# A change to a kernel

A Trainium2 kernel in Tile for eight cores. Each change is traced through the code before it is run; then its result is given, and at the end why.

## The inputs

From the reference program:

~~~python
D_MODEL = 2048
BATCH = 1
SEQ = 256
DEPTH = 1
GRID_W = 64
HEAD_DIM = 128
NA_HEADS = 4
NA_WIN_R = 8
NA_WIN_C = 16
DA_HEADS = 4
DA_QK_DIM = 64
DA_V_DIM = 2 * DA_QK_DIM
DA_BLOCK = 128
GDN_HEADS = 8
GDN_DK = 128
GDN_DV = 128
GDN_CONV = 5
GDN_CHUNK = 64
N_BRANCHES = 3
FFN_HIDDEN = (((8 * D_MODEL + 2) // 3 + 255) // 256) * 256
RMS_EPS = 1e-6
NA_W = NA_HEADS * HEAD_DIM
DA_QK_W = DA_HEADS * 2 * DA_QK_DIM
DA_V_W = DA_HEADS * DA_V_DIM
GDN_K_W = GDN_HEADS * GDN_DK
GDN_V_W = GDN_HEADS * GDN_DV
GDN_CONV_CH = 2 * GDN_K_W + GDN_V_W
IN_SIZES = (NA_W, NA_W, NA_W, DA_QK_W, DA_QK_W, DA_V_W, GDN_K_W, GDN_K_W, GDN_V_W, GDN_V_W, 2 * GDN_HEADS, 2 * GDN_HEADS)
IN_WIDTH = sum(IN_SIZES)
kernel_name = "hybrid_natten_diffattn_gdn_block"
~~~

The reference program's inputs, by name, type and shape, before any split over the cores:

~~~text
x: bfloat16 [1, 256, 2048]
c: bfloat16 [1, 2048]
ada_w: bfloat16 [1, 2048, 12288]
ada_b: bfloat16 [1, 12288]
norm1_g: bfloat16 [1, 2048]
norm2_g: bfloat16 [1, 2048]
w_in: bfloat16 [1, 2048, 7200]
gate_w: bfloat16 [1, 2048, 6144]
gate_b: bfloat16 [1, 6144]
na_qnorm_g: bfloat16 [1, 128]
na_knorm_g: bfloat16 [1, 128]
na_rpb: bfloat16 [1, 4, 15, 31]
da_qnorm_g: bfloat16 [1, 64]
da_knorm_g: bfloat16 [1, 64]
da_lambda: bfloat16 [1, 4, 64]
da_subln_g: bfloat16 [1, 128]
gdn_conv_w: bfloat16 [1, 5, 3072]
gdn_a_log: bfloat16 [1, 2, 8]
gdn_dt_bias: bfloat16 [1, 2, 8]
gdn_norm_g: bfloat16 [1, 128]
w_branch_a: bfloat16 [1, 512, 2048]
w_branch_b: bfloat16 [1, 512, 2048]
w_branch_c: bfloat16 [1, 1024, 2048]
w_out: bfloat16 [1, 2048, 2048]
ffn_w1: bfloat16 [1, 2048, 5632]
ffn_w3: bfloat16 [1, 2048, 5632]
ffn_w2: bfloat16 [1, 5632, 2048]
~~~

## The kernel

This version passes the check below.

~~~python
import math
import numpy as np
import ml_dtypes
from concourse import bass, mybir
BF = mybir.dt.bfloat16
F32 = mybir.dt.float32
A = mybir.AluOpType
F = mybir.ActivationFunctionType
RG = [list(range(8))]
ALL = ("core_a", "core_b", "hbm")
EPS = 1e-6
def input_shard_spec():
    return {k: (None, None, ALL) for k in ("w_branch_a", "w_branch_b", "w_branch_c", "w_out", "ffn_w1", "ffn_w3", "ffn_w2")}
def _consts():
    bf = ml_dtypes.bfloat16
    p = np.arange(128)
    i = np.arange(256)
    ident = np.eye(128)
    tf = [(p[:, None] + 128 * c <= i[None]).astype(float) for c in range(2)]
    tb = [(p[:, None] + 128 * c >= i[None]).astype(float) for c in range(2)]
    lf = []
    for l in range(7):
        b = 1 << l
        r, c = p[:, None], p[None]
        lf.append(((r // (2 * b) == c // (2 * b)) & ((r // b) % 2 == 1) & ((c // b) % 2 == 0)).astype(float))
    lb = [m.T for m in lf]
    flip = np.kron(np.eye(2), np.eye(64)[::-1])
    cst = np.concatenate(tf + tb + lf + lb + [flip], axis=1).astype(bf)
    typ = np.zeros((8, 128, 8), np.float32)
    mty = np.zeros((8, 128, 128), np.float32)
    amask = np.zeros((8, 128, 2, 256), np.float32)
    for r in range(8):
        na = r < 4
        typ[r, :, 0] = na
        typ[r, :, 1] = not na
        if na:
            typ[r, :, 2] = 128 ** -0.5
            typ[r, :, 4] = 1.0
            mty[r] = 1.0 / 128
        else:
            typ[r, :64, 2] = 0.125
            typ[r, 64:, 3] = 0.125
            typ[r, :, 5] = 0.8
            mty[r, :64, :64] = 1.0 / 64
            mty[r, 64:, 64:] = 1.0 / 64
        for t in range(2):
            q = t * 128 + p
            if na:
                qc, kc = q % 64, i % 64
                st = np.clip(qc - 8, 0, 48)
                ok = (kc[None] >= st[:, None]) & (kc[None] < st[:, None] + 16)
                amask[r, :, t] = np.where(ok, 0.0, -1e9)
            else:
                amask[r, :, t] = -(2.0 ** (-2.0 * (r - 3))) * np.abs(q[:, None] - i[None])
    return ident.astype(bf), cst, typ, mty.astype(bf), amask.reshape(8, 128, 512).astype(bf)
class Fill:
    def __init__(self):
        self.q = []
        self.sec = None
        self.need = 0
    def step_sec(self):
        try:
            self.need = next(self.sec)
        except StopIteration:
            self.sec = None
    def one(self):
        while self.q:
            try:
                next(self.q[0])
                break
            except StopIteration:
                self.q.pop(0)
        if self.sec is not None:
            self.need -= 1
            if self.need <= 0:
                self.step_sec()
    def fill(self, n):
        for _ in range(n):
            self.one()
    def run(self, gen):
        for n in gen:
            self.fill(n)
    def drain(self):
        while self.q or self.sec is not None:
            self.one()
def kernel(tc, ins, outs):
    nc = tc.nc
    idn_n, cst_n, typ_n, mty_n, amask_n = _consts()
    cons = dict(idn=nc.inline_tensor(idn_n, name="c_idn"), cst=nc.inline_tensor(cst_n, name="c_cst"),
                typ=nc.inline_tensor(typ_n, name="c_typ"), mty=nc.inline_tensor(mty_n, name="c_mty"),
                amask=nc.inline_tensor(amask_n, name="c_amask"))
    pids = (nc.sync.partition_id(), nc.scalar.partition_id(), nc.gpsimd.partition_id(), nc.vector.partition_id())
    with tc.sbuf_pool(name="keep", bufs=1) as K, tc.sbuf_pool(name="wts", bufs=1) as W, \
            tc.psum_pool(name="ps", bufs=8) as P:
        g = {}
        def kt(name, shape, dt=BF):
            g[name] = K.tile(shape, dt, name=name)
            return g[name]
        hT = kt("hT", [128, 16, 256])
        kt("modS", [128, 4], F32)
        kt("modG", [128, 8, 4], F32)
        kt("w4s", [128, 2, 32])
        kt("w4", [128, 8, 2, 32])
        kt("yaS", [128, 256])
        kt("yaG", [128, 8, 256])
        kt("ycS", [128, 256])
        kt("ycG", [128, 8, 256])
        g["mgS"] = [K.tile([128, 256], BF, name=f"mgS{c}") for c in range(2)]
        g["mgG"] = [K.tile([128, 8, 256], BF, name=f"mgG{c}") for c in range(2)]
        g["x2S"] = [K.tile([128, 257], BF, name=f"x2S{c}") for c in range(2)]
        g["x2G"] = [K.tile([128, 8, 257], BF, name=f"x2G{c}") for c in range(2)]
        kt("ssS", [1, 256], F32)
        kt("ssG", [8, 256], F32)
        g["gS"] = [K.tile([128, 256], BF, name=f"gS{j}") for j in range(6)]
        g["fS"] = [K.tile([128, 256], BF, name=f"fS{t}") for t in range(2)]
        hv = [hT[:, 8 * c:8 * c + 8, :] for c in range(2)]
        g["gG"] = [t[:] for t in g["mgG"]] + [g["yaG"][:], g["ycG"][:]] + hv
        g["fG"] = [t[:].rearrange("p r c -> p (r c)")[:, 0:2048].rearrange("p (r c) -> p r c", r=8) for t in g["x2G"]]
        shared = [t[:] for t in [g["modG"], g["w4"], g["yaG"], g["ycG"]] + g["mgG"] + g["x2G"] + [g["ssG"], hT]]
        with tc.collective(replica_groups=RG, shared_outs=shared, sems=17) as cc:
            sems = list(cc.sems)
            def gather(dst, src, pat="R p c -> S p R c"):
                s = sems.pop(0)
                inc = cc.remote_dma_broadcast_einops(dst, src, remote_sem=s, repeat=pat)
                cc.wait_inc(s, inc, acquire=[dst])
            E_ = mybir.EngineType
            with tc.manual_schedule(engines={E_.PE, E_.Activation, E_.SP, E_.Pool}):
                _body(tc, ins, outs, nc, K, W, P, gather, pids, cons, g)
def _body(tc, ins, outs, nc, K, W, P, gather, pids, cons, g):
    V, S, G, T, SP = nc.vector, nc.scalar, nc.gpsimd, nc.tensor, nc.sync
    pid, pida, pidg, pidv = pids
    hT = g["hT"]
    kt_view = lambda ap: ap.rearrange("(k p) c -> p k c", p=128)
    ds = lambda r, mul, base, n: bass.ds(r * mul + base, n)
    X = mybir.AxisListType.X
    def ps(shape, dt=F32):
        return P.tile(shape, dt, name="ps", tag="ps")
    def w8(name):
        return W.tile([128, 4608], BF, name=name, tag="w8", bufs=6)
    def wtile():
        return W.tile([128, 2816], BF, name="win", tag="win", bufs=8)
    idn = K.tile([128, 128], BF, name="idn")
    ident = idn[:]
    cst = K.tile([128, 1024 + 15 * 128], BF, name="cst")
    TF = [cst[:, 0:256], cst[:, 256:512]]
    TB = [cst[:, 512:768], cst[:, 768:1024]]
    LM = [[cst[:, 1024 + (d * 7 + l) * 128: 1024 + (d * 7 + l + 1) * 128] for l in range(7)] for d in range(2)]
    flip = cst[:, 1024 + 14 * 128:]
    vc = K.tile([16, 128], BF, name="vc")
    va = K.tile([32, 128], BF, name="va")
    vb = K.tile([8, 128], BF, name="vb")
    v2 = K.tile([16, 256], BF, name="v2")
    typ = K.tile([128, 8], F32, name="typ")
    mty = K.tile([128, 128], BF, name="mty")
    amask = K.tile([128, 2, 256], BF, name="amask")
    rpbt = K.tile([128, 2, 4, 64], BF, name="rpbt")
    lamt = K.tile([128, 2, 2, 64], BF, name="lamt")
    alog = K.tile([128, 2], BF, name="alog")
    dtb = K.tile([128, 2], BF, name="dtb")
    xo = K.tile([128, 2, 256], BF, name="xo")
    epsT = K.tile([128, 1], F32, name="epsT")
    V.memset(epsT[:], EPS)
    for t_ in (va, vb, v2):
        V.memset(t_[:], 0.0)
    S.dma_start(out=vc[:], in_=ins["c"][0].rearrange("(a b) -> a b", a=16))
    S.dma_start(out=ident, in_=cons["idn"][:, :])
    S.dma_start(out=v2[0:6, :], in_=ins["ada_b"][0].rearrange("(s c) -> s c", s=6)[:, ds(pida, 256, 0, 256)])
    S.dma_start(out=va[0:16, :], in_=ins["norm1_g"][0].rearrange("(a b) -> a b", a=16))
    S.preload_act_table_set("natural_log_exp_and_others")
    win = ins["w_in"][0]
    w4s, w4 = g["w4s"], g["w4"]
    G.dma_start(out=w4s[:], in_=win[ds(pidg, 256, 0, 256), 7168:7200].rearrange("(k p) c -> p k c", p=128))
    for s_ in range(3):
        G.dma_start(out=va[16 + 5 * s_:21 + 5 * s_, :], in_=ins["gdn_conv_w"][0][:, ds(pidg, 128, 1024 * s_, 128)])
    G.dma_start(out=alog[:], in_=ins["gdn_a_log"][0][:, ds(pidg, 1, 0, 1)].rearrange("a b -> (a b)").partition_broadcast(128))
    G.dma_start(out=dtb[:], in_=ins["gdn_dt_bias"][0][:, ds(pidg, 1, 0, 1)].rearrange("a b -> (a b)").partition_broadcast(128))
    G.dma_start(out=v2[6:9, :], in_=ins["gate_b"][0].rearrange("(s c) -> s c", s=3)[:, ds(pidg, 256, 0, 256)])
    G.dma_start(out=v2[9:10, :], in_=ins["norm2_g"][0:1, ds(pidg, 256, 0, 256)])
    gather(w4[:], w4s[:], "R p k c -> S p R k c")
    def late_smalls():
        G.dma_start(out=typ[:], in_=cons["typ"][ds(pidg, 1, 0, 1), :, :].rearrange("a p c -> p (a c)"))
        G.dma_start(out=lamt[:], in_=ins["da_lambda"][0].rearrange("(a b) c -> a b c", a=2).partition_broadcast(128))
        G.dma_start(out=vb[0:1, :], in_=ins["gdn_norm_g"][0:1, :])
        G.dma_start(out=vb[1:2, :], in_=ins["na_qnorm_g"][0:1, :])
        G.dma_start(out=vb[2:3, :], in_=ins["na_knorm_g"][0:1, :])
        for h_ in range(2):
            G.dma_start(out=vb[3:4, 64 * h_:64 * h_ + 64], in_=ins["da_qnorm_g"][0:1, :])
            G.dma_start(out=vb[4:5, 64 * h_:64 * h_ + 64], in_=ins["da_knorm_g"][0:1, :])
        G.dma_start(out=vb[5:6, :], in_=ins["da_subln_g"][0:1, :])
        G.dma_start(out=mty[:], in_=cons["mty"][ds(pidg, 1, 0, 1), :, :].rearrange("a p c -> p (a c)"))
        G.dma_start(out=amask[:].rearrange("p a b -> p (a b)"), in_=cons["amask"][ds(pidg, 1, 0, 1), :, :].rearrange("a p c -> p (a c)"))
        for qr in range(4):
            src = bass.AP(ins["na_rpb"], (pidg % 4) * 465 + (7 - qr) * 31 - 48, [[1, 64], [31, 4], [1, 64]])
            G.dma_start(out=rpbt[64 * (qr % 2):64 * (qr % 2) + 64, qr // 2, :, :], in_=src)
    ada = kt_view(ins["ada_w"][0])
    gk = kt_view(ins["gate_w"][0])
    wk = kt_view(win)
    P3 = ((0, 3), (3, 6), (6, 9), (9, 12), (12, 16))
    P2 = tuple((a, a + 2) for a in range(0, 16, 2))
    PM = ((0, 3), (3, 6), (6, 9), (9, 12), (12, 14), (14, 16))
    def load_cols(name, src, pieces=P3):
        t = w8(name)
        v = t[:, 0:4096].rearrange("p (k c) -> p k c", k=16)
        for a, b in pieces:
            SP.dma_start(out=v[:, a:b, :], in_=src(a, b))
        return v
    load_ada = lambda sec, pieces=P3: load_cols(f"ada{sec}", lambda a, b: ada[:, a:b, ds(pid, 256, 2048 * sec, 256)], pieces)
    load_gate = lambda br, pieces=P3: load_cols(f"gate{br}", lambda a, b: gk[:, a:b, ds(pid, 256, 2048 * br, 256)], pieces)
    def load_win(colf, pieces=P3):
        v = wtile()[:, 0:2048].rearrange("p (k c) -> p k c", k=16)
        for a, b in pieces:
            SP.dma_start(out=v[:, a:b, :], in_=wk[:, a:b, bass.ds(colf, 128)])
        return v
    xin = ins["x"][0].rearrange("(t p) c -> p t c", p=128)
    x = [wtile()[:, 0:2048] for _ in range(2)]
    for t_ in range(2):
        for a in range(0, 2048, 1024):
            SP.dma_start(out=x[t_][:, a:a + 1024], in_=xin[:, t_, a:a + 1024])
    ada_sh1 = load_ada(0)
    ada_sc1 = load_ada(1)
    acol = lambda off: pid * 128 + (pid // 4) * 1024 + off
    w_k = load_win(pid * 128 + 4096, P2)
    w_q = load_win(pid * 128 + 3072)
    def load_cst(a, b):
        SP.dma_start(out=cst[:, a:b], in_=cons["cst"][:, a:b])
    load_cst(0, 512)
    load_cst(512, 1024)
    w_v = load_win(pid * 128 + 5120)
    load_cst(1024, 1920)
    load_cst(1920, 2944)
    w_aq = load_win(acol(0))
    w_ak = load_win(acol(512))
    w_av = load_win(acol(1024))
    w_g = [load_gate(0)]
    w_z = load_win(pid * 128 + 6144)
    w_g.append(load_gate(1))
    w_g.append(load_gate(2))
    SP.dma_start(out=xo[:], in_=xin[:, :, ds(pid, 256, 0, 256)])
    t = w8("wbr")
    w_br = t[:, 0:4096].rearrange("p (k c) -> p k c", k=16)
    for wi, n, o in (("w_branch_a", 4, 0), ("w_branch_b", 4, 4), ("w_branch_c", 8, 8)):
        for h_ in range(0, n, 2):
            SP.dma_start(out=w_br[:, o + h_:o + h_ + 2, :], in_=kt_view(ins[wi][0])[:, h_:h_ + 2, :])
    ada_gt1 = load_ada(2, PM)
    w_o = load_cols("wout", lambda a, b: kt_view(ins["w_out"][0])[:, a:b, :], PM)
    ada_sc2 = load_ada(4, PM)
    w1v, w3v = kt_view(ins["ffn_w1"][0]), kt_view(ins["ffn_w3"][0])
    w13 = {}
    def load_w13(ks):
        for k in ks:
            v = wtile()[:].rearrange("p (a w c) -> p a w c", a=2, w=2)
            for a in range(2):
                SP.dma_start(out=v[:, a, 0, :], in_=w1v[:, k + 2 * a, :])
                SP.dma_start(out=v[:, a, 1, :], in_=w3v[:, k + 2 * a, :])
                w13[k + 2 * a] = v[:, a]
    load_w13((0, 4))
    ada_sh2 = load_ada(3, PM)
    load_w13((8, 12, 1, 5, 9, 13))
    ada_gt2 = load_ada(5)
    w2 = ins["ffn_w2"][0].rearrange("(r h) c -> r h c", r=8)
    w2t = []
    for s_, rs in enumerate(((0, 1, 2), (3, 4, 5), (6, 7))):
        t = w8(f"w2_{s_}")
        v = t[:].rearrange("p (k c) -> p k c", c=256)
        for n, r_ in enumerate(rs):
            for a, b in ((0, 3), (3, 5)):
                SP.dma_start(out=v[:, 5 * n + a:5 * n + b, :], in_=w2[r_, 128 * a:128 * b, :].rearrange("(j p) c -> p j c", p=128))
        SP.dma_start(out=v[0:64, 15:15 + len(rs), :], in_=w2[rs[0]:rs[0] + len(rs), 640:704, :].rearrange("r p c -> p r c"))
        w2t.append(v)
    def w2at(r_, j):
        s_, n = divmod(r_, 3)
        return w2t[s_][:, 5 * n + j, :] if j < 5 else w2t[s_][0:64, 15 + n, :]
    def sig3(dst, tmp):
        S.activation(tmp, tmp, F.Exp, scale=-1.0)
        S.activation(tmp, tmp, F.Ln, bias=1.0)
        S.activation(dst, tmp, F.Exp, scale=-1.0)
    ssx = K.tile([128, 4], F32, name="ssx")
    rsx = K.tile([128, 2], F32, name="rsx")
    junk = hT[:].rearrange("p (t k) c -> p t (k c)", t=2)
    S.activation(junk[:, 0, :], x[0], F.Square, accum_out=ssx[:, 0:1])
    V.scalar_tensor_tensor(junk[:, 1, 0:1024], x[1][:, 0:1024], 1.0, x[1][:, 0:1024], A.mult, A.mult, accum_out=ssx[:, 1:2])
    S.activation(rsx[:, 0:1], ssx[:, 0:1], F.Ln, bias=epsT[:], scale=1.0 / 2048)
    S.activation(rsx[:, 0:1], rsx[:, 0:1], F.Exp, scale=-0.5)
    S.activation(junk[:, 1, 1024:2048], x[1][:, 1024:2048], F.Square, accum_out=ssx[:, 2:3])
    V.tensor_tensor(ssx[:, 3:4], ssx[:, 1:2], ssx[:, 2:3], A.add)
    S.activation(rsx[:, 1:2], ssx[:, 3:4], F.Ln, bias=epsT[:], scale=1.0 / 2048)
    S.activation(rsx[:, 1:2], rsx[:, 1:2], F.Exp, scale=-0.5)
    dg = [K.tile([128, 128], BF, name=f"dg{t_}") for t_ in range(2)]
    for t_ in range(2):
        V.tensor_scalar(dg[t_][:], ident, rsx[:, t_:t_ + 1], None, A.mult)
    def xtrans(t_):
        for k4 in range(4):
            pt = ps([128, 4, 128])
            for j in range(4):
                T.matmul(pt[:, j, :], x[t_][:, (4 * k4 + j) * 128:(4 * k4 + j + 1) * 128], dg[t_][:], start=True, stop=True)
            (S.copy if k4 % 2 else V.tensor_copy)(hT[:, 4 * k4:4 * k4 + 4, 128 * t_:128 * t_ + 128], pt[:])
    cT = ps([128, 16], BF)
    T.transpose(cT[:], vc[:], ident[0:16, 0:16])
    cc_ = K.tile([128, 16], F32, name="cc_")
    V.tensor_scalar(cc_[:], cT[:], -40.0, None, A.max)
    csg = K.tile([128, 16], F32, name="csg")
    cx = K.tile([128, 16], F32, name="cx")
    V.tensor_copy(cx[:], cc_[:])
    xtrans(0)
    xtrans(1)
    sig3(csg[:], cx[:])
    csil = K.tile([128, 16], BF, name="csil")
    V.tensor_tensor(csil[:], csg[:], cc_[:], A.mult)
    v2T = ps([128, 2, 16], BF)
    for j in range(2):
        T.transpose(v2T[:, j, :], v2[:, 128 * j:128 * j + 128], ident[0:16, 0:16])
    vv2 = K.tile([128, 2, 16], F32, name="vv2")
    V.tensor_copy(vv2[:], v2T[:])
    vaT = ps([128, 32], BF)
    T.transpose(vaT[:], va[:], ident[0:32, 0:32])
    vva = K.tile([128, 32], F32, name="vva")
    V.tensor_copy(vva[:], vaT[:])
    def ada_cols(wts, out_ps, o0):
        for j in range(2):
            for k in range(16):
                T.matmul(out_ps[:, o0 + j:o0 + j + 1], wts[:, k, 128 * j:128 * j + 128], csil[:, k:k + 1], start=k == 0, stop=k == 15)
    modS, modG = g["modS"], g["modG"]
    mp = ps([128, 4])
    ada_cols(ada_sh1, mp, 0)
    ada_cols(ada_sc1, mp, 2)
    V.tensor_tensor(modS[:, 0:2], mp[:, 0:2], vv2[:, :, 0], A.add)
    V.tensor_tensor(modS[:, 2:4], mp[:, 2:4], vv2[:, :, 1], A.add)
    gather(modG[:], modS[:])
    late_smalls()
    g1s = K.tile([128, 8, 2], F32, name="g1s")
    V.scalar_tensor_tensor(g1s[:], modG[:, :, 2:4], 1.0, vva[:, 0:16].rearrange("p (a b) -> p a b", b=2), A.add, A.mult)
    for k in range(16):
        sc_, sh_ = g1s[:, k // 2, k % 2:k % 2 + 1], modG[:, k // 2, k % 2:k % 2 + 1]
        if k % 3 == 2:
            S.activation(hT[:, k, :], hT[:, k, :], F.Identity, bias=sh_, scale=sc_)
        else:
            V.tensor_scalar(hT[:, k, :], hT[:, k, :], sc_, sh_, A.mult, A.add)
    with tc.sbuf_pool(name="early", bufs=1) as E:
        _mix(tc, nc, E, K, ps, hT, sig3, gather, g, locals())
    with tc.sbuf_pool(name="late", bufs=1, reuse_waits="tile") as L:
        mix = L.tile([128, 16, 128], BF, name="mix")
        for k in list(range(0, 16, 2)) + list(range(1, 16, 2)):
            V.tensor_copy(mix[:, k, :].rearrange("p (w c) -> p w c", w=2), w13[k][:, :, 640:704])
        mgG, x2S, x2G, gS, gG, fS, fG = (g[n] for n in ("mgG", "x2S", "x2G", "gS", "gG", "fS", "fG"))
        mp2 = ps([128, 8])
        mod2 = K.tile([128, 4, 2], F32, name="mod2")
        pxo = ps([128, 2, 256])
        for ct in range(2):
            for t_ in range(2):
                T.matmul(pxo[:, ct, 128 * t_:128 * t_ + 128], xo[:, t_, 128 * ct:128 * ct + 128], ident, start=True, stop=True)
        xrT = L.tile([128, 2, 256], F32, name="xrT")
        S.copy(xrT[:], pxo[:])
        for n, (sec, wt) in enumerate(((2, ada_gt1), (4, ada_sc2), (3, ada_sh2))):
            ada_cols(wt, mp2, 2 * n)
            V.tensor_tensor(mod2[:, n, :], mp2[:, 2 * n:2 * n + 2], vv2[:, :, sec], A.add)
        s2g = K.tile([128, 2], F32, name="s2g")
        V.scalar_tensor_tensor(s2g[:], mod2[:, 1, :], 1.0, vv2[:, :, 9], A.add, A.mult)
        for ct in range(2):
            V.tensor_copy(x2S[ct][:, 256:257], mod2[:, 2, ct:ct + 1])
        onc = L.tile([128, 1], BF, name="onc")
        V.memset(onc[:], 1.0)
        on8 = L.tile([8, 128], F32, name="on8")
        V.memset(on8[:], 1.0 / 2048)
        x2 = L.tile([128, 2, 256], F32, name="x2")
        pss = ps([1, 256])
        pwo = [ps([128, 256]) for _ in range(2)]
        def wo(ct, kp):
            for r_ in range(8):
                T.matmul(pwo[ct][:], w_o[:, 2 * r_ + kp, 128 * ct:128 * ct + 128], mgG[kp][:, r_, :], start=kp == 0 and r_ == 0, stop=kp == 1 and r_ == 7)
        wo(0, 0)
        wo(1, 0)
        sqs = []
        for ct in range(2):
            wo(ct, 1)
            V.scalar_tensor_tensor(x2[:, ct, :], pwo[ct][:], mod2[:, 0, ct:ct + 1], xrT[:, ct, :], A.mult, A.add)
            V.tensor_scalar(x2S[ct][:, 0:256], x2[:, ct, :], s2g[:, ct:ct + 1], None, A.mult)
            gather(x2G[ct][:], x2S[ct][:])
            sq = L.tile([128, 256], BF, name=f"xsq{ct}")
            S.activation(sq[:], x2[:, ct, :], F.Square)
            sqs.append(sq)
        for ct in range(2):
            T.matmul(pss[:], onc[:], sqs[ct][:], start=ct == 0, stop=ct == 1)
        ssS, ssG = g["ssS"], g["ssG"]
        V.tensor_copy(ssS[:], pss[:])
        gather(ssG[:], ssS[:], "R p c -> S (R p) c")
        onf = L.tile([128, 128], F32, name="onf")
        V.memset(onf[:], 0.5)
        idf = L.tile([128, 128], F32, name="idf")
        V.tensor_copy(idf[:], ident)
        x2n = L.tile([128, 2, 256], F32, name="x2n")
        px = ps([128, 2, 256])
        for t_ in range(2):
            for ct in range(2):
                T.transpose(px[:, t_, 128 * ct:128 * ct + 128], x2[:, ct, 128 * t_:128 * t_ + 128], idf[:])
        S.copy(x2n[:], px[:])
        pu = {}
        rb = L.tile([128, 256], F32, name="rb")
        def rb_calc():
            prb = ps([128, 256])
            T.matmul(prb[:], on8[:], ssG[:], start=True, stop=True)
            S.activation(rb[:], prb[:], F.Ln, bias=epsT[:])
            S.activation(rb[:], rb[:], F.Exp, scale=-0.5)
            S.preload_act_table_set("exp_and_others")
        def up(u, par):
            if u not in pu:
                pu[u] = ps([128, 257])
            for r_ in range(8):
                k = 2 * r_ + par
                w = w13[k][:, u % 2, 128 * (u // 2):128 * (u // 2) + 128] if u < 10 else mix[:, k, :]
                T.matmul(pu[u][:], w, x2G[par][:, r_, :], start=par == 0 and r_ == 0, stop=par == 1 and r_ == 7)
        def glu(j):
            n = 128 if j < 5 else 64
            bh = L.tile([128, 2], F32, name="bh", bufs=2)
            b2 = L.tile([128, 1], F32, name="b2", bufs=2)
            t1 = L.tile([128, 256], F32, name="t1", bufs=2)
            t3 = L.tile([128, 256], F32, name="t3", bufs=2)
            if j < 5:
                p1, p3 = pu[2 * j][:], pu[2 * j + 1][:]
                V.tensor_tensor(t1[:], p1[:, 0:256], rb[:], A.mult)
                V.tensor_copy(bh[:, 0:1], p1[:, 256:257])
            else:
                p1 = pu[10][:]
                p3s = L.tile([64, 257], F32, name="p3s")
                S.copy(p3s[:], p1[64:128, :])
                p3 = p3s[:]
                V.tensor_tensor(t1[0:64], p1[0:64, 0:256], rb[0:64], A.mult)
                V.tensor_copy(bh[0:64, 0:1], p1[0:64, 256:257])
            V.tensor_scalar(bh[0:n, 1:2], bh[0:n, 0:1], 0.5, None, A.mult)
            th = L.tile([128, 256], F32, name="fth", bufs=2)
            S.activation(th[0:n], t1[0:n], F.Tanh, bias=bh[0:n, 1:2], scale=0.5)
            u1 = L.tile([128, 256], F32, name="fu", bufs=2)
            S.activation(u1[0:n], t1[0:n], F.Identity, bias=bh[0:n, 0:1])
            V.tensor_tensor(t3[0:n], p3[0:n, 0:256], rb[0:n], A.mult)
            V.tensor_copy(b2[0:n], p3[0:n, 256:257])
            V.scalar_tensor_tensor(u1[0:n], th[0:n], 1.0, u1[0:n], A.add, A.mult)
            V.scalar_tensor_tensor(gS[j][0:n], t3[0:n], b2[0:n], u1[0:n], A.add, A.mult)
            gather(gG[j][0:n], gS[j][0:n])
        for u in range(6):
            up(u, 0)
        for u in range(6):
            up(u, 1)
            if u == 0:
                rb_calc()
            if u % 2:
                glu(u // 2)
        for u in range(6, 11):
            up(u, 0)
            up(u, 1)
            if u == 7:
                glu(3)
            if u == 9:
                glu(4)
        glu(5)
        ada_cols(ada_gt2, mp2, 6)
        V.tensor_tensor(mod2[:, 3, :], mp2[:, 6:8], vv2[:, :, 5], A.add)
        pgt = ps([128, 256])
        for ct in range(2):
            dgt = L.tile([128, 128], F32, name=f"dgt{ct}")
            V.tensor_scalar(dgt[:], idf[:], mod2[:, 3, ct:ct + 1], None, A.mult)
            T.matmul(pgt[:, 128 * ct:128 * ct + 128], onf[:], dgt[:], start=True, stop=True)
        gt2b = L.tile([128, 256], F32, name="gt2b")
        S.copy(gt2b[:], pgt[:])
        outv = outs[0][0].rearrange("(t p) c -> t p c", p=128)
        for t_ in range(2):
            pd = ps([128, 256])
            for j in range(6):
                n = 128 if j < 5 else 64
                for r_ in range(8):
                    T.matmul(pd[:], gG[j][0:n, r_, 128 * t_:128 * t_ + 128], w2at(r_, j), start=j == 0 and r_ == 0, stop=j == 5 and r_ == 7)
            fm = L.tile([128, 256], F32, name=f"fm{t_}")
            V.tensor_tensor(fm[:], pd[:], gt2b[:], A.mult)
            V.tensor_tensor(fS[t_][:], fm[:], x2n[:, t_, :], A.add)
            gather(fG[t_], fS[t_][:])
            SP.dma_start(out=outv[t_], in_=fG[t_].rearrange("p r c -> p (r c)"))
def _mix(tc, nc, E, K, ps, hT, sig3, gather, g, env):
    V, S, G, T = nc.vector, nc.scalar, nc.gpsimd, nc.tensor
    w4, typ, mty, amask, rpbt, lamt, alog, dtb, epsT, vva, vv2, vb = (
        env[k] for k in "w4 typ mty amask rpbt lamt alog dtb epsT vva vv2 vb".split())
    TF, TB, LM, flip, ident, pidv, X = (env[k] for k in "TF TB LM flip ident pidv X".split())
    w_k, w_q, w_v, w_aq, w_ak, w_av, w_z, w_g, w_br = (
        env[k] for k in "w_k w_q w_v w_aq w_ak w_av w_z w_g w_br".split())
    FL = Fill()
    def et(name, shape=(128, 256), dt=BF, bufs=1):
        return E.tile(list(shape), dt, name=name, tag=name, bufs=bufs)
    def projT(wt, pt):
        for k in range(16):
            T.matmul(pt, wt[:, k, :], hT[:, k, :], start=k == 0, stop=k == 15)
            yield
    ones = et("ones", (128, 128))
    V.memset(ones[:], 1.0)
    raw = [et(f"raw{s_}", (128, 260)) for s_ in range(3)]
    cd = [et(f"cd{s_}", (128, 5, 128)) for s_ in range(3)]
    for s_ in (1, 0, 2):
        V.memset(raw[s_][:], 0.0)
        for i_ in range(5):
            V.tensor_scalar(cd[s_][:, i_, :], ident, vva[:, 16 + 5 * s_ + i_:17 + 5 * s_ + i_], None, A.mult)
    pk = ps([128, 256])
    for _ in projT(w_k, pk[:]):
        pass
    lgp = ps([128, 2, 32])
    for c in range(2):
        for k in range(16):
            T.matmul(lgp[:, c, :], hT[:, k, 128 * c:128 * c + 128], w4[:, k // 2, k % 2, :], start=k == 0, stop=k == 15)
    V.tensor_copy(raw[1][:, 2:258], pk[:])
    lg = et("lg", (128, 2, 4), F32)
    V.tensor_copy(lg[:], lgp[:].rearrange("p c (g h) -> p c g h", h=8)[:, :, :, bass.ds(pidv, 1)].rearrange("p c g h -> p c (g h)"))
    beta = et("beta", (128, 2, 2), F32)
    bx = et("bx", (128, 2, 2), F32)
    V.tensor_scalar(bx[:], lg[:, :, 0:2], -40.0, None, A.max)
    av = et("av_", (128, 2, 2), F32)
    V.tensor_tensor(av[:], lg[:, :, 2:4], dtb[:].unsqueeze(1).broadcast_to([128, 2, 2]), A.add)
    aab = et("aab", (128, 2, 2), F32)
    S.activation(aab[:], av[:], F.Abs)
    S.activation(aab[:], aab[:], F.Exp, scale=-1.0)
    nA = et("nA", (128, 2), F32)
    S.activation(nA[:], alog[:], F.Exp)
    S.activation(aab[:], aab[:], F.Ln, bias=1.0)
    sig3(beta[:], bx[:])
    sp_ = et("sp_", (128, 2, 2), F32)
    V.scalar_tensor_tensor(sp_[:], av[:], 0.0, aab[:], A.max, A.add)
    gg = et("gg", (128, 2, 2), F32)
    V.scalar_tensor_tensor(gg[:], sp_[:], -1.0, nA[:].unsqueeze(1).broadcast_to([128, 2, 2]), A.mult, A.mult)
    ghl = et("ghl", (128, 2, 2, 2))
    V.tensor_copy(ghl[:, :, :, 0], gg[:])
    V.tensor_tensor(ghl[:, :, :, 1], gg[:], ghl[:, :, :, 0], A.subtract)
    gB = et("gB", (128, 8, 128))
    V.tensor_copy(gB[:], ghl[:].rearrange("p c d h -> p (c d h)").unsqueeze(2).broadcast_to([128, 8, 128]))
    def qproj():
        pq = ps([128, 256])
        yield from projT(w_q, pq[:])
        V.tensor_copy(raw[0][:, 2:258], pq[:])
    ngb = vv2[:, :, 6:9]
    gth = {}
    def gate(b):
        for ct in range(2):
            pg = ps([128, 256])
            for k in range(16):
                T.matmul(pg[:], w_g[b][:, k, 128 * ct:128 * ct + 128], hT[:, k, :], start=k == 0, stop=k == 15)
                yield
            xg = et("xg", dt=F32, bufs=2)
            V.tensor_scalar(xg[:], pg[:], ngb[:, ct, b:b + 1], -40.0, A.add, A.max)
            t_ = et(f"gth{b}{ct}")
            sig3(t_[:], xg[:])
            gth[b, ct] = t_
    def silu(dst, src, shape=(128, 256)):
        xc = et("xc", dt=F32, bufs=2)
        xs = et("xs", dt=F32, bufs=2)
        V.tensor_scalar(xc[:], src, -40.0, None, A.max)
        S.activation(xs[:], xc[:], F.Exp, scale=-1.0)
        yield
        S.activation(xs[:], xs[:], F.Ln, bias=1.0)
        yield
        S.activation(xs[:], xs[:], F.Exp, scale=-1.0)
        V.tensor_tensor(dst, xs[:], xc[:], A.mult)
    vn = et("vn", (128, 2, 128))
    def vproj():
        pv = ps([128, 256])
        yield from projT(w_v, pv[:])
        V.tensor_copy(raw[2][:, 2:258], pv[:])
    def vconv():
        pcv = ps([128, 2, 128])
        for c in range(2):
            for i_ in range(5):
                T.matmul(pcv[:, c, :], raw[2][:, i_ + 128 * c:i_ + 128 * c + 128], cd[2][:, i_, :], start=i_ == 0, stop=i_ == 4)
                if i_ % 2:
                    yield
        for _ in silu(vn[:].rearrange("p a b -> p (a b)"), pcv[:].rearrange("p a b -> p (a b)")):
            pass
    apj = {}
    def aproj(nm, w):
        p_ = ps([128, 256])
        yield from projT(w, p_[:])
        apj[nm] = et(f"ap{nm}", dt=F32)
        V.tensor_copy(apj[nm][:], p_[:])
        apj[nm + "sq"] = et(f"asq{nm}")
        S.activation(apj[nm + "sq"][:], p_[:], F.Square)
    avn = et("avn", (128, 2, 128))
    def avproj():
        pav = ps([128, 2, 128])
        for c in range(2):
            for k in range(16):
                T.matmul(pav[:, c, :], hT[:, k, 128 * c:128 * c + 128], w_av[:, k, :], start=k == 0, stop=k == 15)
                if k % 2:
                    yield
        V.tensor_copy(avn[:], pav[:])
        FL.sec = attn()
    z2 = et("z2")
    def zproj():
        pz = ps([128, 256])
        yield from projT(w_z, pz[:])
        for _ in silu(z2[:], pz[:]):
            pass
    def attn():
        vbT = ps([128, 8], BF)
        T.transpose(vbT[:], vb[:], ident[0:8, 0:8])
        vvb = et("vvb", (128, 8), F32)
        g["vvb"] = vvb
        V.tensor_copy(vvb[:], vbT[:])
        gains = et("gains", (128, 4), F32)
        gt_ = et("gt_", (128, 2), F32)
        V.tensor_scalar(gt_[:], vvb[:, 3:5], typ[:, 1:2], None, A.mult)
        V.scalar_tensor_tensor(gt_[:], vvb[:, 1:3], typ[:, 0:1], gt_[:], A.mult, A.add)
        V.tensor_scalar(gains[:, 0:2], typ[:, 2:4], gt_[:, 0:1], None, A.mult)
        V.tensor_copy(gains[:, 2:3], gt_[:, 1:2])
        V.scalar_tensor_tensor(gains[:, 3:4], vvb[:, 5:6], typ[:, 1:2], typ[:, 0:1], A.mult, A.add)
        le = et("le", (128, 2), F32)
        lpr = et("lpr", (128, 2, 64), F32)
        V.tensor_tensor(lpr[:], lamt[:, :, 0, :], lamt[:, :, 1, :], A.mult)
        V.tensor_reduce(le[:], lpr[:], X, A.add)
        S.activation(le[:], le[:], F.Exp)
        cf = et("cf", (128, 2), F32)
        V.memset(cf[:], 1.0)
        V.tensor_tensor(cf[:, 1:2], le[:, 1:2], le[:, 0:1], A.subtract)
        V.scalar_tensor_tensor(cf[:, 1:2], cf[:, 1:2], -0.2, typ[:, 1:2], A.add, A.mult)
        spn = ps([128, 2, 256])
        for n, nm in enumerate(("q", "k")):
            T.matmul(spn[:, n, :], mty[:], apj[nm + "sq"][:], start=True, stop=True)
        pbi = ps([128, 512])
        T.matmul(pbi[:], flip, rpbt[:].rearrange("p a b c -> p (a b c)"), start=True, stop=True)
        bias = et("abias", (128, 2, 256))
        V.scalar_tensor_tensor(bias[:].rearrange("p a b -> p (a b)"), pbi[:], typ[:, 0:1], amask[:].rearrange("p a b -> p (a b)"), A.mult, A.add)
        arn = et("rn2", (128, 2, 256), F32)
        S.activation(arn[:], spn[:], F.Ln, bias=epsT[:])
        yield 4
        S.activation(arn[:], arn[:], F.Exp, scale=-0.5)
        akT = et("akT")
        V.scalar_tensor_tensor(akT[:], apj["k"][:], gains[:, 2:3], arn[:, 1, :], A.mult, A.mult)
        qm = []
        for m in range(2):
            o_ = et(f"aqT{m}")
            V.scalar_tensor_tensor(o_[:], apj["q"][:], gains[:, m:m + 1], arn[:, 0, :], A.mult, A.mult)
            qm.append(o_)
        yield 10
        pss, nmx, pr, sm, am = [], [], [], [], []
        for t_ in range(2):
            p_ = ps([128, 2, 256])
            for m in range(2):
                T.matmul(p_[:, m, :], qm[m][:, 128 * t_:128 * t_ + 128], akT[:], start=True, stop=False)
                T.matmul(p_[:, m, :], ident, bias[:, t_, :], start=False, stop=True)
            pss.append(p_)
            nmx.append(et(f"nmx{t_}", (128, 2), F32))
            V.tensor_reduce(nmx[t_][:], p_[:], X, A.max, negate=True)
            yield 6
        for t_ in range(2):
            pr.append(et(f"pr{t_}", (128, 2, 256)))
            sm.append(et(f"sm{t_}", (128, 2), F32))
            for m in range(2):
                S.activation(pr[t_][:, m, :], pss[t_][:, m, :], F.Exp, bias=nmx[t_][:, m:m + 1], accum_out=sm[t_][:, m:m + 1])
            rc = et(f"rc{t_}", (128, 2), F32)
            V.reciprocal(rc[:], sm[t_][:])
            V.tensor_tensor(rc[:], rc[:], cf[:], A.mult)
            t0 = et(f"pt0{t_}")
            V.tensor_scalar(t0[:], pr[t_][:, 0, :], rc[:, 0:1], None, A.mult)
            am.append(et(f"am{t_}"))
            V.scalar_tensor_tensor(am[t_][:], pr[t_][:, 1, :], rc[:, 1:2], t0[:], A.mult, A.add)
            yield 8
        ATp = ps([128, 2, 256], BF)
        at = et("at", (128, 2, 256))
        for t_ in range(2):
            for k in range(2):
                T.transpose(ATp[:, k, 128 * t_:128 * t_ + 128], am[t_][:, 128 * k:128 * k + 128], ident)
        V.tensor_copy(at[:], ATp[:])
        yield 5
        po = ps([128, 256])
        for k in range(2):
            T.matmul(po[:], avn[:, k, :], at[:, k, :], start=k == 0, stop=k == 1)
        sq = et("sqo")
        S.activation(sq[:], po[:], F.Square, scale=128 ** -0.5)
        yield 4
        sp2 = ps([128, 256])
        T.matmul(sp2[:], ones[:], sq[:], start=True, stop=True)
        rn = et("rno", dt=F32)
        S.activation(rn[:], sp2[:], F.Ln, bias=epsT[:])
        S.activation(rn[:], rn[:], F.Exp, scale=-0.5)
        V.tensor_scalar(rn[:], rn[:], typ[:, 5:6], typ[:, 4:5], A.mult, A.add)
        V.scalar_tensor_tensor(g["yaS"][:], po[:], gains[:, 3:4], rn[:], A.mult, A.mult)
        gather(g["yaG"][:], g["yaS"][:])
    insts = [(0, 0), (0, 1), (1, 0), (1, 1)]
    rng = {(0, 0): (0, 256), (0, 1): (128, 256), (1, 1): (0, 256), (1, 0): (0, 128)}
    qkT = {s_: et(f"qkT{s_}") for s_ in (1, 0)}
    def qkpath(s_):
        pc = ps([128, 256])
        for i_ in range(5):
            T.matmul(pc[:], cd[s_][:, i_, :], raw[s_][:, i_:i_ + 256], start=i_ == 0, stop=i_ == 4)
        kk = et(f"kk{s_}")
        it = silu(kk[:], pc[:])
        for _ in range(3):
            next(it, None)
            yield 2
        sq = et(f"sqk{s_}")
        V.tensor_tensor(sq[:], kk[:], kk[:], A.mult)
        yield 6
        spn = ps([128, 256])
        T.matmul(spn[:], ones[:], sq[:], start=True, stop=True)
        rn = et("rnk", dt=F32)
        S.activation(rn[:], spn[:], F.Ln, bias=epsT[:])
        S.activation(rn[:], rn[:], F.Exp, scale=-0.5)
        V.scalar_tensor_tensor(qkT[s_][:], kk[:], 1.0 if s_ else 128 ** -0.5, rn[:], A.mult, A.mult)
    Ed = {}
    def decays():
        gcp = ps([128, 2, 2, 2])
        T.matmul(gcp[:, 0, 0, :], TF[0][:, 0:128], ghl[:, 0, 0, :], start=True, stop=True)
        T.matmul(gcp[:, 1, 0, :], TF[0][:, 128:256], ghl[:, 0, 0, :], start=True, stop=False)
        T.matmul(gcp[:, 1, 0, :], TF[1][:, 128:256], ghl[:, 1, 0, :], start=False, stop=True)
        T.matmul(gcp[:, 1, 1, :], TB[1][:, 128:256], ghl[:, 1, 1, :], start=True, stop=True)
        T.matmul(gcp[:, 0, 1, :], TB[1][:, 0:128], ghl[:, 1, 1, :], start=True, stop=False)
        T.matmul(gcp[:, 0, 1, :], TB[0][:, 0:128], ghl[:, 0, 1, :], start=False, stop=True)
        gcol = et("gcol", (128, 2, 2), F32)
        V.tensor_reduce(gcol[:], gcp[:], X, A.add)
        for d in range(2):
            grp = ps([128, 256])
            n = 0
            for c in range(2):
                for h in range(2):
                    T.matmul(grp[:], gB[:, c * 4 + d * 2 + h, :], (TF, TB)[d][c], start=n == 0, stop=n == 3)
                    n += 1
            for c in range(2):
                lo, hi = rng[d, c]
                ar = et("ar", dt=F32, bufs=2)
                V.tensor_scalar(ar[:, lo:hi], grp[:, lo:hi], gcol[:, c, d:d + 1], 0.0, A.subtract, A.min)
                Ed[d, c] = et(f"E{d}{c}")
                S.activation(Ed[d, c][:, lo:hi], ar[:, lo:hi], F.Exp)
    def gdn():
        yield from qkpath(1)
        decays()
        yield 8
        kkp = ps([128, 2, 256])
        for c in range(2):
            T.matmul(kkp[:, c, :], qkT[1][:, 128 * c:128 * c + 128], qkT[1][:], start=True, stop=True)
        AT = {}
        for d, c in insts:
            lo, hi = rng[d, c]
            AT[d, c] = et(f"AT{d}{c}")
            V.scalar_tensor_tensor(AT[d, c][:, lo:hi], kkp[:, c, lo:hi], beta[:, c, d:d + 1], Ed[d, c][:, lo:hi], A.mult, A.mult)
        yield 4
        id4 = et("id4", (128, 2, 2, 128))
        V.tensor_copy(id4[:].rearrange("p a b c -> p (a b) c"), ident.unsqueeze(1).broadcast_to([128, 4, 128]))
        TU = [id4, id4]
        qp = qkpath(0)
        PT = {}
        for l in range(7):
            yn = []
            for d in range(2):
                pt = ps([128, 2, 128])
                for c in range(2):
                    T.matmul(pt[:, c, :], AT[d, c][:, 128 * c:128 * c + 128], TU[d][:, c, 0, :], start=True, stop=True)
                y_ = et(f"yn{d}", (128, 2, 128), bufs=2)
                V.scalar_tensor_tensor(y_[:], pt[:], -1.0, LM[d][l].unsqueeze(1).broadcast_to([128, 2, 128]), A.mult, A.mult)
                yn.append(y_)
                yield 2
            next(qp, None)
            nTU = []
            flat = lambda t_: t_[:].rearrange("p a b c -> p (a b c)")
            for d in range(2):
                pn = ps([128, 2, 2, 128])
                if d:
                    T.matmul(flat(pn), ident, flat(TU[d]), start=True, stop=False)
                nt = et(f"tu{d}", (128, 2, 2, 128), bufs=2)
                for c in range(2):
                    Tm, Um = TU[d][:, c, 0, :], TU[d][:, c, 1, :]
                    if l < 6:
                        T.matmul(pn[:, c, 0, :], Um, yn[d][:, c, :], start=not d, stop=not d)
                    T.matmul(pn[:, c, 1, :], yn[d][:, c, :], Um, start=not d, stop=not d or c == 1)
                o = 0 if l < 6 else 1
                if d:
                    S.copy(nt[:, :, o:2, :], pn[:, :, o:2, :])
                else:
                    V.tensor_tensor(nt[:, :, o:2, :], pn[:, :, o:2, :], TU[d][:, :, o:2, :], A.add)
                nTU.append(nt)
                yield 2
            TU = nTU
            if l == 4:
                kqp = ps([128, 2, 256])
                for c in range(2):
                    T.matmul(kqp[:, c, :], qkT[1][:, 128 * c:128 * c + 128], qkT[0][:], start=True, stop=True)
            if l >= 5:
                for d, c in insts[2 * (l - 5):2 * (l - 5) + 2]:
                    lo, hi = rng[d, c]
                    PT[d, c] = et(f"PT{d}{c}")
                    V.scalar_tensor_tensor(PT[d, c][:, lo:hi], kqp[:, c, lo:hi], beta[:, c, d:d + 1], Ed[d, c][:, lo:hi], A.mult, A.mult)
                    sl = slice(128 * c, 128 * c + 128)
                    V.tensor_tensor(PT[d, c][:, sl], PT[d, c][:, sl], (TF, TB)[d][c][:, sl], A.mult)
        Z = {}
        order = {0: (0, 1), 1: (1, 0)}
        for step in range(2):
            rhs = {}
            for d in range(2):
                c = order[d][step]
                if step == 0:
                    rhs[d] = vn[:, c, :]
                else:
                    c0 = order[d][0]
                    pr_ = ps([128, 128])
                    T.matmul(pr_[:], AT[d, c0][:, 128 * c:128 * c + 128], Z[d, c0][:], start=True, stop=True)
                    r_ = et(f"r{d}", (128, 128))
                    V.tensor_tensor(r_[:], vn[:, c, :], pr_[:], A.subtract)
                    rhs[d] = r_[:]
            if step:
                yield 5
            for d in range(2):
                c = order[d][step]
                pz_ = ps([128, 128])
                T.matmul(pz_[:], TU[d][:, c, 1, :], rhs[d], start=True, stop=True)
                Z[d, c] = et(f"Z{d}{c}", (128, 128))
                (S.copy if d else V.tensor_copy)(Z[d, c][:], pz_[:])
            yield 5
        pog = ps([128, 256])
        seq = [(0, 0), (1, 1), (0, 1), (1, 0)]
        for n, (d, c) in enumerate(seq):
            lo, hi = rng[d, c]
            T.matmul(pog[:, lo:hi], Z[d, c][:], PT[d, c][:, lo:hi], start=n == 0, stop=n == 3)
        sq = et("sqo")
        S.activation(sq[:], pog[:], F.Square, scale=128 ** -0.5)
        oz = et("oz", dt=F32)
        yield 4
        while "vvb" not in g or zgen in FL.q:
            yield 1
        V.scalar_tensor_tensor(oz[:], pog[:], g["vvb"][:, 0:1], z2[:], A.mult, A.mult)
        sp2 = ps([128, 256])
        T.matmul(sp2[:], ones[:], sq[:], start=True, stop=True)
        rn = et("rno", dt=F32)
        S.activation(rn[:], sp2[:], F.Ln, bias=epsT[:])
        S.activation(rn[:], rn[:], F.Exp, scale=-0.5)
        V.tensor_tensor(g["ycS"][:], oz[:], rn[:], A.mult)
        gather(g["ycG"][:], g["ycS"][:])
        yield 1
    zgen = zproj()
    FL.q = [qproj(), vproj(), aproj("q", w_aq), vconv(), aproj("k", w_ak), avproj(), gate(0), zgen, gate(1), gate(2)]
    FL.run(gdn())
    FL.drain()
    acc = []
    yaG, ycG = g["yaG"], g["ycG"]
    def prod(b, ct):
        pb = ps([128, 256])
        ks = ((0, 4), (4, 8), (8, 16))[b]
        for k in range(*ks):
            src = yaG[:, k, :] if k < 8 else ycG[:, k - 8, :]
            T.matmul(pb[:], w_br[:, k, 128 * ct:128 * ct + 128], src, start=k == ks[0], stop=k == ks[1] - 1)
        return pb
    for ct in range(2):
        ms = []
        for b in range(2):
            pb = prod(b, ct)
            m_ = et("xc" if b else "xs", dt=F32, bufs=2)
            V.tensor_tensor(m_[:], gth[b, ct][:], pb[:], A.mult)
            ms.append(m_)
        V.tensor_tensor(ms[0][:], ms[0][:], ms[1][:], A.add)
        acc.append(ms[0])
    for ct in range(2):
        pb = prod(2, ct)
        m_ = et("xc", dt=F32, bufs=2)
        V.tensor_tensor(m_[:], gth[2, ct][:], pb[:], A.mult)
        V.tensor_tensor(g["mgS"][ct][:], acc[ct][:], m_[:], A.add)
        gather(g["mgG"][ct][:], g["mgS"][ct][:])
~~~

## The check

Each version is built for the chip and then run in the instruction-level simulator with its race detector on. The run must end, and the outputs must be finite and agree with the reference within bounds. A version can fail by a data race, a semaphore race, a deadlock, NaN or inf, wrong values, a read of memory that it has not written, or a refusal by the build. The simulator fills memory that was never written with NaN and refuses most reads of bytes that still belong to an earlier tile. Tile gives a tile its slot at its first write; tiles of one tag take their slots in the order in which the code first writes them, while other ready work may be reordered; a deadlock over slots is found when the kernel is built. The race detector takes semaphore waits and drains, with what follows from them, as order. Queue order serves between TensorE's matmuls and transposes, except in the row-tile case below; on another engine it does not order a compute instruction's write after an earlier compute instruction's read, whatever the distance. It also counts as data races, when nothing orders them, two engines on one PSUM bank and 32-partition quadrant, reads included; two matmuls from different row tiles of one tiling mode into one bank and quadrant; and two Pool instructions in which different Q7 cores both read or both write the same 16 partitions, the cores being counted from each operand's start partition. A wait on an engine's compute instruction covers its earlier compute instructions. Most reads of SBUF or PSUM bytes last written under another tensor's name are refused, padding included.

## Change 1, to the kernel above

~~~diff
--- before.py
+++ after.py
@@ -225,13 +225,13 @@
         SP.dma_start(out=cst[:, a:b], in_=cons["cst"][:, a:b])
     load_cst(0, 512)
     load_cst(512, 1024)
+    w_g = [load_gate(0)]
     w_v = load_win(pid * 128 + 5120)
     load_cst(1024, 1920)
     load_cst(1920, 2944)
     w_aq = load_win(acol(0))
     w_ak = load_win(acol(512))
     w_av = load_win(acol(1024))
-    w_g = [load_gate(0)]
     w_z = load_win(pid * 128 + 6144)
     w_g.append(load_gate(1))
     w_g.append(load_gate(2))
@@ -243,7 +243,6 @@
             SP.dma_start(out=w_br[:, o + h_:o + h_ + 2, :], in_=kt_view(ins[wi][0])[:, h_:h_ + 2, :])
     ada_gt1 = load_ada(2, PM)
     w_o = load_cols("wout", lambda a, b: kt_view(ins["w_out"][0])[:, a:b, :], PM)
-    ada_sc2 = load_ada(4, PM)
     w1v, w3v = kt_view(ins["ffn_w1"][0]), kt_view(ins["ffn_w3"][0])
     w13 = {}
     def load_w13(ks):
@@ -254,8 +253,10 @@
                 SP.dma_start(out=v[:, a, 1, :], in_=w3v[:, k + 2 * a, :])
                 w13[k + 2 * a] = v[:, a]
     load_w13((0, 4))
+    ada_sc2 = load_ada(4, PM)
+    load_w13((8, 12))
     ada_sh2 = load_ada(3, PM)
-    load_w13((8, 12, 1, 5, 9, 13))
+    load_w13((1, 5, 9, 13))
     ada_gt2 = load_ada(5)
     w2 = ins["ffn_w2"][0].rearrange("(r h) c -> r h c", r=8)
     w2t = []
@@ -339,8 +340,6 @@
         _mix(tc, nc, E, K, ps, hT, sig3, gather, g, locals())
     with tc.sbuf_pool(name="late", bufs=1, reuse_waits="tile") as L:
         mix = L.tile([128, 16, 128], BF, name="mix")
-        for k in list(range(0, 16, 2)) + list(range(1, 16, 2)):
-            V.tensor_copy(mix[:, k, :].rearrange("p (w c) -> p w c", w=2), w13[k][:, :, 640:704])
         mgG, x2S, x2G, gS, gG, fS, fG = (g[n] for n in ("mgG", "x2S", "x2G", "gS", "gG", "fS", "fG"))
         mp2 = ps([128, 8])
         mod2 = K.tile([128, 4, 2], F32, name="mod2")
@@ -443,6 +442,9 @@
                 rb_calc()
             if u % 2:
                 glu(u // 2)
+            if u == 3:
+                for k in range(16):
+                    V.tensor_copy(mix[:, k, :].rearrange("p (w c) -> p w c", w=2), w13[k][:, :, 640:704])
         for u in range(6, 11):
             up(u, 0)
             up(u, 1)
@@ -825,7 +827,7 @@
         gather(g["ycG"][:], g["ycS"][:])
         yield 1
     zgen = zproj()
-    FL.q = [qproj(), vproj(), aproj("q", w_aq), vconv(), aproj("k", w_ak), avproj(), gate(0), zgen, gate(1), gate(2)]
+    FL.q = [qproj(), gate(0), vproj(), aproj("q", w_aq), vconv(), aproj("k", w_ak), avproj(), zgen, gate(1), gate(2)]
     FL.run(gdn())
     FL.drain()
     acc = []
~~~

### Trace

1. The diff, hunk by hunk.
 - `w_g = [load_gate(0)]` moves ahead of `w_v` on the SP queue (tag `w8`).
 - `ada_sc2 = load_ada(4, PM)` moves behind `load_w13((0, 4))`, and `load_w13` is split into (0,4), (8,12) and (1,5,9,13) (tags `w8`, `win`).
 - The sixteen DVE copies into `mix` move from the start of the late section into the `up`/`glu` loop at `u == 3`.
 - `FL.q` places `gate(0)` second, ahead of `vproj()`, instead of after `avproj()`.

2. Do the `w8` slots (6) still line up? The order before is ada0, ada1, gate0, gate1, gate2, wbr, ada2, wout, ada4, ada3, ada5, w2_0, w2_1, w2_2. After the change it is the same sequence, so ada4 still inherits the slot of gate0, ada3 that of gate1 and ada5 that of gate2. Slot pairing is unchanged.

3. Do the `win` slots (8) still line up? x0, x1, w_k, w_q, w_v, w_aq, w_ak and w_av fill the eight. Then w_z takes the slot of x0, w13 tile 0 that of x1, 4 that of w_k, 8 that of w_q, 12 that of w_v, 1 that of w_aq, 5 that of w_ak, 9 that of w_av and 13 that of w_z. The order is as before.

4. Can the SP queue block itself? SP is in the `manual_schedule` set, so ada4 stalls everything behind it until the `gate(0)` matmuls release their tile. Of data and slots those matmuls need only load_gate(0), `hT` and a PSUM slot; PE is in the set too, and the SP loads that its earlier instructions need are issued ahead of ada4. Behind ada4 are w13 tiles 8 and 12, ada3 and later loads, which are first used in the late section. `w_br`, needed in `prod`, is issued earlier. No cycle follows from the SP moves.

5. Is `mix` written before it is read? The copies at `u == 3` read `w13[k][:, :, 640:704]`, whose keys 0..15 are all set by the three `load_w13` calls. Each copy has shape [128,2,64], matching `mix[:, k, :]` viewed with w=2. The first reader is `up(10, 0)`, later in the code. DVE from SBUF to SBUF is a legal operand pair, and Tile tracks the dependency. This hunk holds.

6. The `FL.q` hunk changes when code is emitted: the queued generators write their instructions only as `FL` steps them. Which tiles does `gdn()` read that a filler generator writes? They are `raw[0]` (qproj), `vn` (vconv), `z2` (zproj) and `vvb` (attn). The last two are guarded by `while "vvb" not in g or zgen in FL.q: yield 1`. The first two have no guard, so step counts decide.

7. Fill steps granted before each reader. `qkpath(1)` yields 2, 2, 2, 6 = 12. After `decays()` comes `yield 8`, giving 20. After AT comes `yield 4`, giving 24. Each `l` trip has two `yield 2` in the `yn` loop and two in the `nTU` loop, or 8. At l=0 the call `next(qp, None)` comes after 24+4 = 28 steps. After l=6 the total is 24 + 7·8 = 80. The yields inside `qp` are swallowed by `next` and grant nothing.

8. `raw[0]`: `projT` yields 16 times, so steps 1–16 belong to qproj. Step 17 exhausts it, emits `V.tensor_copy(raw[0]...)` and enters the next generator. At 28 steps the copy is emitted, so this reader is satisfied.

9. `vn` in the old order: qproj 1–16, vproj 17–32, aproj q 33–48, vconv 49–52 (yields at `i_` = 1, 3 for each c). Step 53 runs `silu` into `vn`. That is well under 80.

10. `vn` in the new order: qproj 1–16; gate(0) has 2·16 = 32 yields, so 17–48; vproj 49–64; aproj q 65–80; vconv would start at step 81 and `silu` into `vn` would be emitted at step 85. `FL.sec` is still None, and it does not advance the queue in any case.

11. At exactly 80 steps `gdn()` reaches `for step in range(2)`. With step 0, `rhs[d] = vn[:, c, :]`, and no yield separates this from `T.matmul(pz_[:], TU[d][:, c, 1, :], rhs[d], ...)`. The matmul for d=0 reads `vn[:, 0, :]` and that for d=1 reads `vn[:, 1, :]`. The only writer of `vn` is the `silu` in vconv, not yet emitted. PE is in program order and Tile derives dependencies from traced order, so no RAW edge can point to a later write. Is there an initial memset of `vn`? None: `vn = et("vn", (128, 2, 128))` only allocates. The read is of a tile that has not been written and does not yet hold a slot.

12. Weighing: slots, SP order and `mix` hold. The missing write of `vn` is fixed by emission order, on every schedule. The forecast is a failure by reading memory never written, met at the first `pz_` matmul; NaN in `Z` would only be its consequence.

Verdict before the run: it reads memory that it has not written, or goes out of bounds (chance of passing: 3 in 100).

### Result

The version read memory that it had not written, or went out of bounds.

~~~text
concourse.bass_interp.WorkerFailure: Worker process crashed during simulation: 1 (exit code 1), 2 (exit code 1), 3 (exit code 1), 4 (exit code 1), 5 (exit code 1), 6 (exit code 1), 7 (exit code 1), 8 (exit code 1)
Worker 1 raised RuntimeError: Attempt to read data for sbuf tensor vn_659 (id: 107) accessed memory that's uninitialized
(The other workers' errors are in this exception's `raised`, and on stderr.)
~~~

## Trying a fix

Steps 10 and 11 found this fault: `vn_659` in the message is the tile `vn`, read by the first `pz_` matmul after 80 fill steps. A repair must emit `vconv()` sooner. Moving it directly behind `vproj()` also keeps `gate(0)` second, as the change wants.

~~~diff
--- before.py
+++ after.py
@@ -828,5 +828,5 @@
         yield 1
     zgen = zproj()
-    FL.q = [qproj(), gate(0), vproj(), aproj("q", w_aq), vconv(), aproj("k", w_ak), avproj(), zgen, gate(1), gate(2)]
+    FL.q = [qproj(), gate(0), vproj(), vconv(), aproj("q", w_aq), aproj("k", w_ak), avproj(), zgen, gate(1), gate(2)]
     FL.run(gdn())
     FL.drain()
~~~

`vproj` ends after step 64, `vconv` takes 65 to 68, and `silu` into `vn` is emitted at step 69, before the read at 80. `avproj` still ends after 116 and `zgen` leaves at 133, before `attn` takes `sqo` at about 164, so the gather order holds. The remaining risk is the later slot of `mix`, or a PSUM slot conflict that the new queue order brings; both look small. Chance of passing: 88 in 100.

The patched version passed the check.

The pass confirms that emitting `silu` into `vn` at step 69 cures the fault; no chip run was made. The order stays bound to counts, as neither `vn` nor `raw[0]` has a guard. `aproj("q", w_aq)` no longer lies between the `raw[2]` copy and `vconv()`. "A repair must emit `vconv()` sooner" is too strong: `gdn()` could yield until it had run. The message names no reader. The SP and `mix` hunks were not run alone.

## Why change 1 failed

The deciding rule is Tile's: a dependency follows traced order, so a write emitted after the read cannot be its producer. Before the change `silu` into `vn` came at step 53, 27 steps ahead of the read at 80. Only that distance protected it.

A chip would be harmed: the matmul would multiply stale SBUF bytes, as no write of `vn` precedes it.

The trace in hindsight. The forecast before the run was right. Step 11 decided it, resting on the counts of steps 7 and 10, which hold when recounted, as do the old step 53 of step 9 and the slot orders of steps 2 and 3.

The result settles the doubt of step 6 about `vn`. The read of `raw[0]` at 28 was fed by the copy emitted at 17, as step 8 stated. That the first `pz_` matmul was the reader is likely, and rests on the code. The patched version passed, so no second fault lay behind the first in this check.

To carry over. When work in a step-driven filler queue is reordered, add up the steps granted before each unguarded read in the main generator and compare them with the step at which the filler emits the write. Membership guards for some tiles, as for `z2` and `vvb`, say nothing of the others.
